# A change to a kernel

A Trainium2 kernel in raw Bass. Each change is traced through the code before it is run; then its result is given, and at the end why.

## The inputs

From the reference program:

~~~python
D_MODEL = 2048
BATCH = 1
SEQ = 256
DEPTH = 2
GRID_W = 64
CTX_LEN = 256
HEAD_DIM = 128
NORM_EPS = 1e-6
NA_HEADS = 8
NA_WIDTH = NA_HEADS * HEAD_DIM
NA_WIN_ROWS = 8
NA_WIN_COLS = 16
CONV_WIDTH = D_MODEL // 2
CONV_KERNEL = 31
EVEN_SPLITS = (NA_WIDTH, NA_WIDTH, NA_WIDTH, NA_WIDTH, CONV_WIDTH, CONV_WIDTH, CONV_WIDTH)
EVEN_IN = sum(EVEN_SPLITS)
EVEN_MIX = NA_WIDTH + CONV_WIDTH
GQA_HEADS = D_MODEL // HEAD_DIM
GQA_KV_HEADS = 4
GQA_GROUP = GQA_HEADS // GQA_KV_HEADS
GQA_WIDTH = GQA_HEADS * HEAD_DIM
GQA_KV_WIDTH = GQA_KV_HEADS * HEAD_DIM
ODD_SPLITS = (GQA_WIDTH, GQA_KV_WIDTH, GQA_KV_WIDTH, GQA_WIDTH)
ODD_IN = sum(ODD_SPLITS)
Q_BLOCK = 128
ROPE_THETA = 10000.0
N_EVEN = (DEPTH + 1) // 2
N_ODD = DEPTH // 2
kernel_name = "hybrid_natten_conformer_gqa_prefix_dit"
_drawn_inputs = setup_inputs
def setup_inputs(seed: int = 0) -> dict:
    key = jax.random.key(seed)
    ks = jax.random.split(key, 24)
    f32 = jnp.float32
    nrm = lambda k, shape, s: jax.random.normal(k, shape, f32) * s
    D = D_MODEL
    return {
        "x": nrm(ks[0], (BATCH, SEQ, D), 1.0),
        "c": nrm(ks[1], (BATCH, D), 1.0),
        "ctx": nrm(ks[2], (BATCH, CTX_LEN, D), 1.0),
        "c_ctx": nrm(ks[3], (D,), 1.0),
        "norm_g": 1.0 + nrm(ks[4], (DEPTH, D), 0.02),
        "w_mod": nrm(ks[5], (DEPTH, D, 3 * D), 0.5 * D ** -0.5),
        "b_mod": nrm(ks[6], (DEPTH, 3 * D), 0.02),
        "e_w_in": nrm(ks[7], (N_EVEN, D, EVEN_IN), D ** -0.5),
        "e_rpb": nrm(ks[8], (N_EVEN, NA_HEADS, 2 * NA_WIN_ROWS - 1, 2 * NA_WIN_COLS - 1), 0.02),
        "e_dw_w": nrm(ks[9], (N_EVEN, CONV_KERNEL, CONV_WIDTH), CONV_KERNEL ** -0.5),
        "e_dw_b": nrm(ks[10], (N_EVEN, CONV_WIDTH), 0.02),
        "e_ln_g": 1.0 + nrm(ks[11], (N_EVEN, CONV_WIDTH), 0.02),
        "e_ln_b": nrm(ks[12], (N_EVEN, CONV_WIDTH), 0.02),
        "e_w_out": nrm(ks[13], (N_EVEN, EVEN_MIX, D), EVEN_MIX ** -0.5),
        "o_w_in": nrm(ks[14], (N_ODD, D, ODD_IN), D ** -0.5),
        "o_q_norm": 1.0 + nrm(ks[15], (N_ODD, HEAD_DIM), 0.02),
        "o_k_norm": 1.0 + nrm(ks[16], (N_ODD, HEAD_DIM), 0.02),
        "o_w_out": nrm(ks[17], (N_ODD, GQA_WIDTH, D), GQA_WIDTH ** -0.5),
        "final_norm_g": 1.0 + nrm(ks[18], (D,), 0.02),
    }
def setup_inputs(seed=0):
    import zlib
    import numpy as np
    out = dict(_drawn_inputs(seed))
    spreads = {}
    factors = {'ctx': 3.198,
     'norm_g': 8.0,
     'b_mod': 5.998,
     'e_rpb': 8.0,
     'e_dw_b': 8.0,
     'e_ln_g': 8.0,
     'e_ln_b': 8.0,
     'o_q_norm': 8.0,
     'o_k_norm': 8.0,
     'final_norm_g': 2.84}
    for name, (base, spread) in spreads.items():
        noise = np.random.default_rng([zlib.crc32(name.encode()), seed]).standard_normal(out[name].shape)
        drawn = base * np.exp(spread * noise) if base else spread * noise
        out[name] = __import__('jax').numpy.asarray(drawn.astype(out[name].dtype))
    for name, factor in factors.items():
        out[name] = (out[name] * factor).astype(out[name].dtype)
    return out
~~~

## The kernel

This version passes the check below. Parts that the changes do not touch are left out, as marked.

~~~python
import concourse.bass as bass
from concourse import mybir
from contextlib import ExitStack
F32 = mybir.dt.float32
F32R = mybir.dt.float32r
ALU = mybir.AluOpType
ACT = mybir.ActivationFunctionType
AX = mybir.AxisListType
P = 128
D = 2048
KT = D // P
LAT = 256
CTX = 256
TOK = LAT + CTX
HEAD = 128
NA_HEADS = 8
CONV_TILES = 8
# ... lines 18 to 20 left out
GRID_W = 64
WIN_COLS = 16
RPB_ROWS, RPB_COLS = 15, 31
BIAS_ROWS = 6
BIAS_W = BIAS_ROWS * GRID_W
KV_HEADS = 4
# ... lines 27 to 30 left out
C_GB = 6 * (NA_HEADS - 1)
C_OUT0 = C_GB + CONV_TILES
C_KV = C_OUT0 + KT
C_QG = C_KV + 2 * KV_HEADS
C_OUT1 = C_QG + 2 * Q_HEADS
CHUNKS = C_OUT1 + KT
PAIRS = KT // 2
PAIR_UNITS = 8
# ... lines 39 to 41 left out
GROUP = 512
UNIT_KT = 3
UNITS = -(-KT // UNIT_KT)
# ... lines 45 to 53 stand in the diff
LN_G = 3 * KT
LN_B = LN_G + CONV_TILES
DW_B = LN_B + CONV_TILES
# ... lines 57 to 60 left out
def backbone(nc, xT, cond, w_mod_first, w_mod, b_mod, w_first, weights, prm, dw_w, rpb, rope, consts, mask, sel, out):
    with ExitStack() as ctx:
# ... lines 63 to 66 left out
        act_hi = sb("act_hi", [P, KT, TOK], F32R)
        act_lo = sb("act_lo", [P, KT, TOK], F32R)
        F = sb("F", [P, KT, TOK])
        w_raw = sb("w_raw", [P, 2, KT, P])
        w_hi = sb("w_hi", [P, 2, KT, P], F32R)
        w_lo = sb("w_lo", [P, 2, KT, P], F32R)
# ... lines 73 to 75 left out
        bmod = sb("bmod", [P, 96, 2])
        modc = sb("modc", [P, 96, 2])
        gain = sb("gain", [P, KT, 2])
# ... lines 79 to 81 left out
        ident, rot, ones, flip = kst[:, 0, :], kst[:, 1, :], kst[:, 2, :], kst[:, 3, :]
# ... lines 83 to 85 left out
        ring_flat = mod_ring[:].rearrange("p a b -> p (a b)")
        unit_slot = [ring_flat[:, UNIT_KT * GROUP * i:UNIT_KT * GROUP * (i + 1)] for i in range(2)]
# ... lines 88 to 94 left out
        def carve(at, *shape):
            n = 1
            for x in shape:
                n *= x
            v = arena[:, at:at + n]
            if len(shape) == 1:
                return v
            if len(shape) == 2:
                return v.rearrange("p (a b) -> p a b", a=shape[0])
            return v.rearrange("p (a b c) -> p a b c", a=shape[0], b=shape[1])
        xr = carve(0, 2, TOK)
        hbuf = carve(1024, 2, TOK)
        rs = carve(2048, TOK)
# ... lines 108 to 113 stand in the diff
        v_sb = carve(1024, TOK)
        vT = carve(1536, 4, P)
        prob = carve(2048, 3, TOK)
# ... lines 117 to 130 left out
        kT = carve(0, KV_HEADS, TOK)
        v1 = carve(2048, KV_HEADS, 4 * P)
# ... lines 133 to 135 left out
        t2 = carve(5632, TOK)
        rr = carve(6144, TOK)
        prob1 = carve(6656, 2, TOK)
# ... lines 139 to 144 stand in the diff
        first_ring = [(mod_ring[:, w] if w < MOD_RING else ring_more[:, w - MOD_RING]).rearrange("p (k c) -> p k c", k=2)
                      for w in range(PAIR_UNITS)]
# ... lines 147 to 149 left out
        ps = [ctx.enter_context(nc.psum_tensor(f"bank{b}", [P, 512], F32)) for b in range(8)]
        g_bank = ps[0:2]
        s_bank = ps[2:5]
        o_bank = ps[5]
        m_bank = ps[6]
# ... lines 155 to 162 left out
        d_unit = [sem(f"d_unit{i}") for i in range(2)]
# ... lines 164 to 168 left out
        lo_done = sem("lo_done")
        gemm_done = sem("gemm_done")
# ... lines 171 to 174 left out
        act_hi_done = sem("act_hi_done")
        act_lo_done = sem("act_lo_done")
# ... lines 177 to 184 left out
        modT_done = sem("modT_done")
        modc_ready = sem("modc_ready")
        mod_step = sem("mod_step")
# ... lines 188 to 194 left out
        xr_ready = sem("xr_ready")
# ... lines 196 to 203 left out
        v_ready = sem("v_ready")
        vT_done = sem("vT_done")
        vT_ready = sem("vT_ready")
# ... lines 207 to 217 left out
        mix_ready = sem("mix_ready")
# ... lines 219 to 232 left out
        vcur_ready = sem("vcur_ready")
        out_ready = sem("out_ready")
# ... lines 235 to 242 stand in the diff
        R_OUT0 = R_GB + CONV_TILES
        R_G = R_OUT0 + KT
        R_OUT1 = R_G + Q_HEADS
        @block.sync
        def _(sp):
            def load_w(n, s):
# ... lines 249 to 258 stand in the diff
                        sp.wait_ge(slice_lo, 2 * p + r - 3)
                    sp.dma_start(s_raw[2 * odd + r], w_first[2 * p + r]).then_inc(d_slice[2 * odd + r], 16)
            def load_pair(p, first=False):
# ... lines 262 to 265 left out
            def load_bias(i):
                if not (isinstance(i, int) and i == 0):
                    sp.wait_ge(bias_turned, i)
                for half in range(2):
                    at = (5 - half) * RPB_COLS + WIN_COLS - GRID_W
                    src = rpb[i, at:at + GRID_W].unsqueeze(1).unsqueeze(1)
# ... lines 272 to 288 left out
            sp.wait_ge(slice_lo, KT - 2)
            load_w(0, 0)
# ... lines 291 to 334 stand in the diff
                sp.wait_ge(out_ready, 4 * g + 4)
                sp.dma_start(out[:, 4 * g:4 * g + 4], F[:, 4 * g:4 * g + 4, LAT:TOK]).then_inc(d_out, 16)
            sp.wait_ge(d_out, 64)
        @block.tensor
        def _(pe):
            def gemm(n, s, width, ready=None, after=None):
                for q in range(4):
                    pe.wait_ge(lo_done, quarter(n, s, q))
                    for k in range(4 * q, 4 * q + 4):
                        if ready is not None:
                            pe.wait_ge(act_lo_done, ready + k + 1)
                        o = g_bank[s][:, 0:width]
                        nc.tensor.matmul(o, w_hi[:, s, k], act_hi[:, k, 0:width], start=(k == 0), stop=False)
                        nc.tensor.matmul(o, w_hi[:, s, k], act_lo[:, k, 0:width], start=False, stop=False)
                        last = nc.tensor.matmul(o, w_lo[:, s, k], act_hi[:, k, 0:width], start=False, stop=(k == KT - 1))
                    last.then_inc(gemm_done, 1)
                    if after and q in after:
                        after[q]()
            def group_turn(n, end, streams=2):
                pe.wait_ge(mod_step, end)
                pe.wait_ge(modc_ready, PAIRS + n)
# ... lines 356 to 362 stand in the diff
                for w in (2 * st, 2 * st + 1):
                    pe.wait_ge(d_mod[w], 16 * (p + 1))
                if st == 0 and not (isinstance(p, int) and p == 0):
                    pe.wait_ge(modrow_ready, p)
                for j in range(4):
                    last = nc.tensor.matmul(m_bank[32 * j:32 * j + 32, :], s32[:, 4 * st + j], first_ring[2 * st + j // 2][:, j % 2],
# ... lines 369 to 377 left out
            def bias_turn(i):
                pe.wait_ge(d_rpb, 32 * (i + 1))
                if isinstance(i, int) and i == 0:
                    pe.wait_ge(modc_ready, PAIRS)
                else:
                    pe.wait_ge(bias_masked, i)
                nc.tensor.matmul(t_bank[:, 0:BIAS_W], flip, bias_rev[:], start=True, stop=True).then_inc(bias_turned, 1)
# ... lines 385 to 432 left out
            def v_transpose(i):
                pe.wait_ge(v_ready, i + 1)
                for t in range(4):
                    last = nc.tensor.transpose(o_bank[:, P * t:P * t + P], v_sb[:, P * t:P * t + P], ident)
                last.then_inc(vT_done, 1)
            def p_transpose(i):
                pe.wait_ge(prob_ready, 4 * i + 4)
                for b in range(2):
                    for r in range(2):
                        at = LAT * b + P * r
                        nc.tensor.transpose(s_bank[0][:, at:at + P], prob[:, r, P * b:P * b + P], ident)
                for b in range(2):
                    for r in range(2):
                        nc.tensor.transpose(s_bank[1 + b][:, P * r:P * r + P], prob[:, r, LAT + P * b:LAT + P * b + P], ident)
                    for r in range(2):
                        last = nc.tensor.transpose(s_bank[1 + b][:, LAT + P * r:LAT + P * r + P],
                                                   prob[:, 2, CTX * r + P * b:CTX * r + P * b + P], ident)
                last.then_inc(pT_done, 1)
            def attend(i):
# ... lines 452 to 454 left out
                for b in range(2):
                    nc.tensor.matmul(o_bank[:], vT[:, 2 + b], probT[:, 1 + b], start=(b == 0), stop=False)
                for b in range(2):
                    last = nc.tensor.matmul(o_bank[:, 0:LAT], vT[:, b], probT[:, 0, LAT * b:LAT * b + LAT], start=False, stop=(b == 1))
                last.then_inc(pv_done, 1)
            def head(i, before=None):
                n = 3 * i - 3
                gemm(n, 0, TOK, after={1: lambda: bias_turn(i), **(before and {0: before[0], 2: before[1]} or {})})
                pe.wait_ge(dve_read, 2 * i + 1)
                gemm(n, 1, TOK, after=before and {2: before[2]})
                if before:
                    before[3]()
                pe.wait_ge(tb_ready, i + 1)
                gemm(n + 1, 0, TOK)
                pe.wait_ge(dve_read, 2 * i + 2)
                gemm(n + 1, 1, TOK)
                pe.wait_ge(qk_ready, 2 * i + 1)
                gemm(n + 2, 0, TOK, after={0: lambda: scores(i)})
                gemm(n + 2, 1, TOK, after={0: lambda: v_transpose(i), 1: lambda: group_turn(i - 1, group_base(i)),
                                             2: lambda: p_transpose(i)})
                attend(i)
            def scores_0():
                pe.wait_ge(tb_ready, 1)
                pe.wait_ge(v_ready, 1)
                pe.wait_ge(dve_read, 2)
                scores(0)
            def v_transpose_0():
                pe.wait_ge(dve_read, 3)
                v_transpose(0)
            pe.wait_ge(qk_ready, 1)
            head(1, before=[scores_0, v_transpose_0, lambda: p_transpose(0), lambda: attend(0)])
            with pe.Fori(2, NA_HEADS) as i:
                head(i)
            pe.wait_ge(conv_ready, 2 * CONV_TILES)
            sum_features(s1, TOK)
            pe.wait_ge(dve_read, R_GB - 1)
            gemm(C_GB // 2, 0, TOK)
# ... lines 492 to 500 left out
            group_turn(HEAD_GROUPS - 1, group_base(HEAD_GROUPS))
            def out0(j, first=False):
                for t in range(4):
# ... lines 504 to 534 stand in the diff
                    nc.tensor.matmul(s_bank[r][:], q_rope[:, P * r:P * r + P], kT[:, a // SHARE], start=True, stop=True).then_inc(scores_done, 1)
            def p_transpose1(a):
                pe.wait_ge(prob_ready, 4 * NA_HEADS + 2 * a + 2)
                for b in range(4):
                    for r in range(2):
                        at = LAT * (b % 2) + P * r
                        last = nc.tensor.transpose(s_bank[b // 2][:, at:at + P], prob1[:, r, P * b:P * b + P], ident)
                last.then_inc(pT_done, 1)
            def attend1(a):
# ... lines 544 to 547 left out
                for b in range(4):
                    last = nc.tensor.matmul(o_bank[:, 0:LAT], v_cur[:, P * b:P * b + P],
                                            pT1[:, b // 2, LAT * (b % 2):LAT * (b % 2) + LAT], start=(b == 0), stop=(b == 3))
                last.then_inc(pv_done, 1)
            def q_sums(j):
                pe.wait_ge(kg_ready, 2 * KV_HEADS + 2 * j + 2)
# ... lines 554 to 560 stand in the diff
                pe.wait_ge(dve_read, R_G + a + 1)
                gemm(C_QG // 2 + 1 + a, 1, LAT, after={0: lambda: q_sums(a + 1), 1: lambda: p_transpose1(a)})
# ... lines 563 to 566 left out
            with pe.Fori(0, KT // 2) as m:
                for s in range(2):
                    pe.wait_ge(dve_read, R_OUT1 + 2 * m + s - 1)
                    gemm(C_OUT1 // 2 + m, s, LAT, ready=3 * KT if s == 0 else None)
            pe.wait_ge(sq_added, 3 * KT)
# ... lines 572 to 594 stand in the diff
            for k in range(KT):
                if k % 4 == 0:
# ... lines 597 to 601 left out
            def pair_hi(g, odd):
                for r in range(2):
                    slot, k = 2 * odd + r, 4 * g + 2 * odd + r
# ... lines 605 to 660 left out
            split_hi(0, 1)
            exps(0)
            vT_out(0)
# ... lines 664 to 674 stand in the diff
                nc.scalar.activation(z2[:, s], zb[:, s], ACT.Identity, bias=par[:, LN_B:LN_B + CONV_TILES][:, bass.ds(i, 1)],
                                     scale=par[:, LN_G:LN_G + CONV_TILES][:, bass.ds(i, 1)]).then_inc(z2_ready, 1)
                act.wait_ge(z2_ready, i + 1)
                nc.scalar.activation(tz[:, s], z2[:, s], ACT.Tanh, scale=0.5).then_inc(tz_ready, 1)
            for i in range(CONV_TILES):
# ... lines 680 to 682 left out
                nc.scalar.activation(tz[:, i % 2], F[:, CONV_TILES + i], ACT.Square).then_inc(ln_sq, 1)
            gate_tanh(0, 0)
            root(ln_rs, 3, TOK, CONV_TILES * P)
# ... lines 686 to 699 stand in the diff
                    act.wait_ge(sq_added, KT + 2 * m + s - 1)
                    nc.scalar.activation(sq[:, s], F[:, 2 * m + s], ACT.Square).then_inc(sq_ready, 1)
# ... lines 702 to 725 stand in the diff
                nc.scalar.activation(ksq[:, 0:LAT], g_bank[0][:, 0:LAT], ACT.Square).then_inc(kg_ready, 1)
                nc.scalar.activation(kg[:, 0:LAT], g_bank[0][:, 0:LAT], ACT.Copy, scale=qscale[:]).then_inc(kg_ready, 1)
                split_hi(C_QG // 2 + j + 1, 0)
# ... lines 729 to 766 left out
        def _(dve):
# ... lines 768 to 778 left out
            def mod_rows(n, steps):
                dve.wait_ge(mod_used, steps)
# ... lines 781 to 792 stand in the diff
                            ins = nc.vector.tensor_scalar(o, w, s32[:, k, st:st + 1], None, ALU.mult)
                        else:
# ... lines 795 to 816 stand in the diff
            nc.vector.scalar_tensor_tensor(hbuf[:, 1], hbuf[:, 0], 1.0, silu, ALU.add, ALU.mult).then_inc(init_done, 1)
            dve.wait_ge(init_done, 1)
            nc.vector.tensor_scalar(silu, hbuf[:, 1], 0.5, None, ALU.mult).then_inc(s_ready, 1)
# ... lines 820 to 913 left out
            pT_out(0)
# ... lines 915 to 940 stand in the diff
            dve.wait_ge(ln_mean, 1)
            for i in range(CONV_TILES):
                nc.vector.tensor_tensor(F[:, CONV_TILES + i], F[:, CONV_TILES + i], ln_mu, ALU.subtract).then_inc(ln_centred, 1)
# ... lines 944 to 952 left out
            for g in range(CONV_TILES // 2):
# ... lines 954 to 960 stand in the diff
                    dve.wait_ge(mix_ready, NA_HEADS + i)
                    nc.vector.scalar_tensor_tensor(sg, tg, 1.0, g_bank[s][:], ALU.add, ALU.mult).then_inc(dve_read, 1)
# ... lines 963 to 966 left out
                    nc.vector.scalar_tensor_tensor(tile, z2[:, s], 0.25, sg, ALU.mult, ALU.mult).then_inc(mix_ready, 1)
            group_columns(HEAD_GROUPS - 1, REST + 4 * (HEAD_GROUPS - 1))
            dve.wait_ge(act_lo_done, 2 * KT)
# ... lines 970 to 976 stand in the diff
                    dve.wait_ge(gemm_done, quarter(C_OUT0 // 2 + 2 * j + t // 2, s, 3))
                    for stream in range(2):
                        t0 = LAT * stream
                        ins = nc.vector.scalar_tensor_tensor(F[:, k, t0:t0 + LAT], g_bank[s][:, t0:t0 + LAT],
# ... lines 981 to 1007 stand in the diff
                dve.wait_ge(kg_ready, 2 * j + 2)
                nc.vector.tensor_tensor(t1[:, 0:width], kg[:, 0:width], cos, ALU.mult).then_inc(rope_step, 1)
                dve.wait_ge(rot_done, j + 1)
                nc.vector.tensor_tensor(t2[:, 0:width], m_bank[:, 0:width], sin, ALU.mult).then_inc(rope_step, 1)
                dve.wait_ge(root_ready, 3 + j + 1)
                nc.vector.reciprocal(rr[:, 0:width], rr[:, 0:width]).then_inc(rr_ready, 1)
                dve.wait_ge(rope_step, 3 * j + 2)
                nc.vector.tensor_tensor(t1[:, 0:width], t1[:, 0:width], t2[:, 0:width], ALU.add).then_inc(rope_step, 1)
# ... lines 1016 to 1023 stand in the diff
                    nc.vector.tensor_reduce(neg_max[:, r:r + 1], s_bank[r][:], AX.X, ALU.max, negate=True).then_inc(max_ready, 1)
                if not (isinstance(a, int) and a == 0):
                    dve.wait_ge(pv_done, NA_HEADS + a)
# ... lines 1027 to 1071 left out
        def _(pool):
            def split_lo(n, s):
                for q in range(4):
# ... lines 1075 to 1085 stand in the diff
                    nc.gpsimd.tensor_tensor(act_lo[:, k, 0:t1_ - t0], F[:, k, t0:t1_], act_hi[:, k, 0:t1_ - t0], ALU.subtract).then_inc(act_lo_done, 1)
            def splits(first, end):
                with pool.Fori(first // 2, end // 2) as n:
                    for s in range(2):
                        split_lo(n, s)
            nc.gpsimd.memset(eps[:], EPS).then_inc(eps_ready, 1)
            def pair_lo(g, odd):
                for r in range(2):
                    slot = 2 * odd + r
# ... lines 1095 to 1102 left out
            with pool.Fori(1, PAIRS // 2) as g:
                for odd in range(2):
# ... lines 1105 to 1114 stand in the diff
def kernel(x, c, ctx, c_ctx, norm_g, w_mod, b_mod, e_w_in, e_rpb, e_dw_w, e_dw_b, e_ln_g, e_ln_b,
           e_w_out, o_w_in, o_q_norm, o_k_norm, o_w_out, final_norm_g):
# ... lines 1117 to 1127 left out
    wm = A(w_mod)
    first = wm[0, :, :2 * D].reshape(PAIR_UNITS, 2, P, 2, PAIRS, 2, P)[:, :, :, ::-1]
# ... lines 1130 to 1137 stand in the diff
    W = NA_HEADS * HEAD
    q, k, v, ga, ua, ub, gb = (W * n for n in range(7))
# ... lines 1140 to 1193 left out
~~~

## The check

Each version is built for the chip and then run in the instruction-level simulator with its race detector on. The run must end, and the outputs must be finite and agree with the reference within bounds. A version can fail by a data race, a semaphore race, a deadlock, NaN or inf, wrong values, a read of memory that it has not written, or a refusal by the build. The simulator fills memory that was never written with NaN and refuses most reads of bytes that still belong to an earlier tile.

## Change 1, to the kernel above

~~~diff
--- before.py
+++ after.py
@@ -45,9 +45,13 @@
 REST = 2 * KT
 GATE1 = 48 + 2 * KT
 BOTH = 2 * KT
+UNIT1_KT = 2
+UNITS1 = KT // UNIT1_KT
 STEP_0 = 3
 OUT_GROUPS = 4
 HEAD_GROUPS = NA_HEADS
+GROUPS = HEAD_GROUPS + OUT_GROUPS
+GATE_GROUPS = 4
 SLICE_SLOTS = 4
 SLICE = 6 * P
 G_NORM0, G_NORM1, G_FINAL = 0, KT, 2 * KT
@@ -108,6 +112,8 @@
         sq = carve(2560, 2, TOK)
         sqacc = carve(3584, TOK)
         xres = carve(4096, 2, TOK)
+        xr1 = carve(4096, 4, TOK)
+        hbuf1 = carve(6144, 4, TOK)
         ring_more = carve(5120, PAIR_UNITS - MOD_RING, MOD_COLS)
         q_sb = carve(0, TOK)
         k_sb = carve(512, TOK)
@@ -139,6 +145,7 @@
         pT1 = carve(7680, 2, TOK)
         q_rope = carve(8704, LAT)
         sg1 = carve(8960, LAT)
+        unit1_slot = [ring_flat[:, UNIT1_KT * GROUP:2 * UNIT1_KT * GROUP], carve(8192, UNIT1_KT * GROUP)]
         tg1 = mod_ring[:, 3, 0:LAT]
         v_cur = mod_ring[:, 2, 0:4 * P]
         v_raw = mod_ring[:, 3, 512:1024]
@@ -235,8 +242,8 @@
         block = ctx.enter_context(nc.Block())
         def group_base(n):
             return STEP_0 + BOTH * n
-        def out_base(j):
-            return STEP_0 + BOTH * HEAD_GROUPS + (BOTH + KT) * j
+        def gate_base(j):
+            return STEP_0 + BOTH * GROUPS + KT * j
         def quarter(n, s, q):
             return 8 * n + 4 * s + q + 1
         R_GB = 1 + 2 * NA_HEADS
@@ -249,10 +256,16 @@
                 if not (isinstance(n, int) and n == 0):
                     sp.wait_ge(lo_done, quarter(n - 1, s, 3))
                 sp.dma_start(w_raw[:, s], weights[2 * n + s]).then_inc(d_w[s], 16)
-            def load_unit(n, base, u, streams=2):
-                sp.wait_ge(mod_step, base + streams * UNIT_KT * (u - 1) if u >= 2 else base - 1 + u)
+            def load_unit(n, u):
+                sp.wait_ge(mod_step, group_base(n) + (2 * UNIT_KT * (u - 1) if u >= 2 else u - 1))
                 width = GROUP * min(UNIT_KT, KT - UNIT_KT * u)
                 sp.dma_start(unit_slot[u % 2][:, 0:width], w_mod[n, :, UNIT_KT * GROUP * u:UNIT_KT * GROUP * u + width]).then_inc(d_unit[u % 2], 16)
+            def load_unit1(j, u):
+                if isinstance(j, int) and j == 0 and u < 2:
+                    sp.wait_ge(mod_step, gate_base(0))
+                else:
+                    sp.wait_ge(mod_step, gate_base(j) + (UNIT1_KT * (u - 1) if u >= 1 else -UNIT1_KT))
+                sp.dma_start(unit1_slot[u % 2], w_mod[GROUPS + j, :, UNIT1_KT * GROUP * u:UNIT1_KT * GROUP * (u + 1)]).then_inc(d_unit[u % 2], 16)
             def load_slices(p, first=False, odd=0):
                 for r in range(2):
                     if not first:
@@ -291,44 +304,58 @@
             sp.wait_ge(slice_lo, KT)
             load_w(0, 1)
             for u in range(2):
-                load_unit(0, group_base(0), u)
-            with sp.Fori(1, NA_HEADS) as i:
+                load_unit(0, u)
+            def load_head(i, first=False):
                 load_bias(i)
                 for j in range(6):
                     load_w(3 * i - 3 + j // 2 + 1, j % 2)
-                    if j < UNITS - 2:
-                        load_unit(i - 1, group_base(i - 1), j + 2)
-                    else:
-                        load_unit(i, group_base(i), j + 2 - UNITS)
+                    if not first:
+                        load_unit(i - 1 + (j + 2) // UNITS, (j + 2) % UNITS)
+                if first:
+                    for j in range(6):
+                        load_unit(i - 1 + (j + 2) // UNITS, (j + 2) % UNITS)
+            load_head(1, first=True)
+            with sp.Fori(2, NA_HEADS) as i:
+                load_head(i)
             for j in range(CONV_TILES):
                 load_w(C_GB // 2 + j // 2 + 1, j % 2)
                 if 1 <= j < UNITS - 1:
-                    load_unit(HEAD_GROUPS - 1, group_base(HEAD_GROUPS - 1), j + 1)
+                    load_unit(HEAD_GROUPS - 1, j + 1)
                 elif j >= UNITS:
-                    load_unit(HEAD_GROUPS, out_base(0), j - UNITS)
+                    load_unit(HEAD_GROUPS, j - UNITS)
             sp.wait_ge(act_lo_done, 2 * KT)
             for s in range(2):
                 sp.dma_start(xres[:, s], xT[:, s]).then_inc(d_res[s], 16)
             def load_out0(j, last=False):
-                n, both, one = HEAD_GROUPS + 2 * j, out_base(j), out_base(j) + BOTH
                 for t in range(4):
                     load_w(C_OUT0 // 2 + 2 * j + t // 2 + 1, t % 2)
                     if not (last and t >= 2):
                         sp.wait_ge(dve_read, R_OUT0 + 4 * j + t + 1)
                         sp.dma_start(xres[:, t % 2], xT[:, 4 * j + t + 2]).then_inc(d_res[t % 2], 16)
-                    for u in ((2, 3), (4, 5), (), ())[t]:
-                        load_unit(n, both, u)
-                    for u in ((), (0,), (1, 2, 3), (4, 5))[t]:
-                        load_unit(n + 1, one, u, streams=1)
-                    if t == 3 and not last:
-                        for u in range(2):
-                            load_unit(n + 2, out_base(j + 1), u)
+                    for u in ((2,), (3,), (4, 5), (6, 7))[t]:
+                        if u < UNITS:
+                            load_unit(HEAD_GROUPS + j, u)
+                        elif not last:
+                            load_unit(HEAD_GROUPS + j + 1, u - UNITS)
             with sp.Fori(0, OUT_GROUPS - 1) as j:
                 load_out0(j)
             load_out0(OUT_GROUPS - 1, last=True)
-            sp.wait_ge(mod_step, out_base(OUT_GROUPS))
+            for u in range(2):
+                load_unit1(0, u)
             sp.dma_start(rope_t, rope).then_inc(d_rope, 16)
-            with sp.Fori(C_KV // 2 + 1, CHUNKS // 2) as n:
+            def load_kv(j, last=False):
+                for s in range(2):
+                    load_w(C_KV // 2 + 1 + j, s)
+                    for u in range(3 * s + 2, 3 * s + 5):
+                        load_unit1(j, u)
+                if not last:
+                    for u in range(2):
+                        load_unit1(j + 1, u)
+            load_kv(0)
+            with sp.Fori(1, KV_HEADS - 1) as j:
+                load_kv(j)
+            load_kv(KV_HEADS - 1, last=True)
+            with sp.Fori(C_QG // 2 + 1, CHUNKS // 2) as n:
                 for s in range(2):
                     load_w(n, s)
             for g in range(4):
@@ -356,7 +383,8 @@
                 for f in range(GROUP // P):
                     for st in range(streams):
                         src = mod_acc[:, st] if streams == 2 else modrow[:]
-                        last = nc.tensor.matmul(m_bank[:, streams * f + st:streams * f + st + 1], src[:, P * f:P * f + P], ones[:, 0:1],
+                        bank = m_bank if streams == 2 else s_bank[2]
+                        last = nc.tensor.matmul(bank[:, streams * f + st:streams * f + st + 1], src[:, P * f:P * f + P], ones[:, 0:1],
                                                 start=True, stop=True)
                 last.then_inc(modT_done, 1)
             def pair_step(p, st):
@@ -504,31 +532,46 @@
                     pe.wait_ge(dve_read, R_OUT0 + 4 * j + t - 1)
                     gemm(C_OUT0 // 2 + 2 * j + t // 2, t % 2, TOK, ready=KT if first and t == 0 else None)
                     if t == 1 and not first:
-                        group_turn(HEAD_GROUPS + 2 * j - 1, out_base(j), streams=1)
-                    if t == 3:
-                        group_turn(HEAD_GROUPS + 2 * j, out_base(j) + BOTH)
+                        group_turn(HEAD_GROUPS + j - 1, group_base(HEAD_GROUPS + j))
             out0(0, first=True)
             with pe.Fori(1, OUT_GROUPS) as j:
                 out0(j)
+            group_turn(GROUPS - 1, group_base(GROUPS))
             pe.wait_ge(sq_added, 2 * KT)
             sum_features(sqacc, TOK)
-            group_turn(HEAD_GROUPS + 2 * OUT_GROUPS - 1, out_base(OUT_GROUPS), streams=1)
             pe.wait_ge(dve_read, R_G)
-            with pe.Fori(0, KV_HEADS) as j:
-                def v_transpose1():
-                    pe.wait_ge(v_ready, NA_HEADS + j + 1)
-                    pe.wait_ge(vT_ready, NA_HEADS + j)
-                    pe.wait_ge(mix_ready, 2 * NA_HEADS)
-                    for t in range(4):
-                        last = nc.tensor.transpose(o_bank[:, P * t:P * t + P], v_raw[:, P * t:P * t + P], ident)
-                    last.then_inc(vT_done, 1)
-                gemm(C_KV // 2 + j, 0, TOK, ready=2 * KT)
-                gemm(C_KV // 2 + j, 1, TOK, after={0: v_transpose1})
+            def gate_turn(j):
+                group_turn(GROUPS + j, gate_base(j + 1), streams=1)
+            def v_transpose1(j):
+                pe.wait_ge(v_ready, NA_HEADS + j + 1)
+                pe.wait_ge(vT_ready, NA_HEADS + j)
+                pe.wait_ge(mix_ready, 2 * NA_HEADS)
+                for t in range(4):
+                    last = nc.tensor.transpose(o_bank[:, P * t:P * t + P], v_raw[:, P * t:P * t + P], ident)
+                last.then_inc(vT_done, 1)
+            def k_sums(j):
                 pe.wait_ge(root_ready, 3 + j)
                 pe.wait_ge(kg_ready, 2 * j + 2)
                 pe.wait_ge(roped, j + 1)
                 nc.tensor.matmul(t_bank[:], ones, ksq, start=True, stop=True).then_inc(ss_done, 1)
                 nc.tensor.matmul(m_bank[:], rot, kg, start=True, stop=True).then_inc(rot_done, 1)
+            for k in range(KT):
+                q = k // 4
+                for s in range(2):
+                    if k % 4 == 0:
+                        pe.wait_ge(lo_done, quarter(C_KV // 2, s, q))
+                    pe.wait_ge(act_lo_done, 2 * KT + k + 1)
+                    nc.tensor.matmul(g_bank[s][:], w_hi[:, s, k], act_hi[:, k], start=(k == 0), stop=False)
+                    nc.tensor.matmul(g_bank[s][:], w_hi[:, s, k], act_lo[:, k], start=False, stop=False)
+                    last = nc.tensor.matmul(g_bank[s][:], w_lo[:, s, k], act_hi[:, k], start=False, stop=(k == KT - 1))
+                    if k % 4 == 3:
+                        last.then_inc(gemm_done, 1)
+            k_sums(0)
+            v_transpose1(0)
+            with pe.Fori(1, KV_HEADS) as j:
+                gemm(C_KV // 2 + j, 0, TOK, after={1: lambda: gate_turn(j - 1)})
+                gemm(C_KV // 2 + j, 1, TOK, after={0: lambda: v_transpose1(j)})
+                k_sums(j)
             def scores1(a):
                 pe.wait_ge(roped, 1 + KV_HEADS + a + 1)
                 for r in range(2):
@@ -554,7 +597,7 @@
                 pe.wait_ge(roped, 1 + KV_HEADS + j)
                 nc.tensor.matmul(t_bank[:, 0:LAT], ones, ksq[:, 0:LAT], start=True, stop=True).then_inc(ss_done, 1)
                 nc.tensor.matmul(m_bank[:, 0:LAT], rot, kg[:, 0:LAT], start=True, stop=True).then_inc(rot_done, 1)
-            gemm(C_QG // 2, 0, LAT)
+            gemm(C_QG // 2, 0, LAT, after={1: lambda: gate_turn(KV_HEADS - 1)})
             gemm(C_QG // 2, 1, LAT, after={0: lambda: q_sums(0)})
             with pe.Fori(0, Q_HEADS - 1) as a:
                 gemm(C_QG // 2 + 1 + a, 0, LAT, after={0: lambda: scores1(a)})
@@ -572,23 +615,24 @@
             sum_features(sqacc[:, 0:LAT], LAT)
         @block.scalar
         def _(act):
-            def split_hi(n, s):
+            def split_hi(n, s, together=False):
                 act.wait_ge(d_w[s], 16 * (n + 1))
                 for q in range(4):
                     if not (isinstance(n, int) and n == 0):
-                        act.wait_ge(gemm_done, quarter(n - 1, s, q))
+                        act.wait_ge(gemm_done, 8 * (n - 1) + 2 * q + s + 1 if together else quarter(n - 1, s, q))
                     nc.scalar.activation(w_hi[:, s, 4 * q:4 * q + 4], w_raw[:, s, 4 * q:4 * q + 4], ACT.Copy).then_inc(hi_done, 1)
             def root(dst, n, width, count):
                 act.wait_ge(sum_done, n)
                 nc.scalar.activation(dst, t_bank[:, 0:width], ACT.Sqrt, bias=eps[:], scale=1.0 / count).then_inc(root_ready, 1)
             def norm_tile(layer, k, s):
+                x, h = (xr, hbuf) if layer == 0 else (xr1, hbuf1)
                 act.wait_ge(xr_ready, KT * layer + k + 1)
-                nc.scalar.activation(hbuf[:, s, LAT:TOK], xr[:, s, LAT:TOK], ACT.Identity,
+                nc.scalar.activation(h[:, s, LAT:TOK], x[:, s, LAT:TOK], ACT.Identity,
                                      bias=modc[:, 48 * layer:48 * layer + KT, 1][:, bass.ds(k, 1)],
                                      scale=gain[:, :, 1][:, bass.ds(k, 1)]).then_inc(h_ctx, 1)
                 act.wait_ge(h_ctx, KT * layer + k + 1)
                 act.wait_ge(h_lat, KT * layer + k + 1)
-                nc.scalar.activation(act_hi[:, k], hbuf[:, s], ACT.Copy).then_inc(act_hi_done, 1)
+                nc.scalar.activation(act_hi[:, k], h[:, s], ACT.Copy).then_inc(act_hi_done, 1)
             act.wait_ge(d_cond, 16)
             act.wait_ge(eps_ready, 1)
             nc.scalar.activation(hbuf[:, 0], s32[:], ACT.Tanh, scale=0.5).then_inc(cond_tanh, 1)
@@ -664,11 +708,12 @@
             head(1, before=lambda: pT_out(0))
             with act.Fori(2, NA_HEADS) as i:
                 head(i)
-            def gate_tanh(g, s):
+            def gate_tanh(g, s, split=True):
                 act.wait_ge(gemm_done, quarter(C_GB // 2 + g, s, 3))
                 act.wait_ge(dve_read, R_GB + 2 * g + s)
                 nc.scalar.activation(tg, g_bank[s][:], ACT.Tanh, scale=0.5).then_inc(tg_ready, 1)
-                split_hi(C_GB // 2 + g + 1, s)
+                if split:
+                    split_hi(C_GB // 2 + g + 1, s)
             def gate_norm(g, s):
                 i = 2 * g + s
                 act.wait_ge(z_ready, i + 1)
@@ -686,14 +731,24 @@
             gate_norm(0, 0)
             gate_tanh(0, 1)
             gate_norm(0, 1)
-            with act.Fori(1, CONV_TILES // 2) as g:
+            with act.Fori(1, CONV_TILES // 2 - 1) as g:
                 for s in range(2):
                     gate_tanh(g, s)
                     gate_norm(g, s)
-            act.wait_ge(gemm_done, 4 * C_OUT0)
-            act.wait_ge(mix_ready, 2 * NA_HEADS)
-            with act.Fori(0, KT) as k:
+            g = CONV_TILES // 2 - 1
+            gate_tanh(g, 0)
+            gate_norm(g, 0)
+            gate_norm(g, 1)
+            for q in range(3):
+                act.wait_ge(gemm_done, quarter(C_GB // 2 + g, 1, q))
+                for k in range(4 * q, 4 * q + 4):
+                    act.wait_ge(mix_ready, k + 1)
+                    nc.scalar.activation(act_hi[:, k], F[:, k], ACT.Copy).then_inc(act_hi_done, 1)
+            gate_tanh(g, 1, split=False)
+            for k in range(12, KT):
+                act.wait_ge(mix_ready, k + 1)
                 nc.scalar.activation(act_hi[:, k], F[:, k], ACT.Copy).then_inc(act_hi_done, 1)
+            split_hi(C_OUT0 // 2, 1)
             with act.Fori(0, KT // 2) as m:
                 for s in range(2):
                     act.wait_ge(dve_read, R_OUT0 + 2 * m + s + 1)
@@ -702,24 +757,32 @@
                     split_hi(C_OUT0 // 2 + m + 1, s)
             root(rs, 4, TOK, D)
             act.wait_ge(gain_ready, PAIRS + 1)
-            with act.Fori(0, KT // 2) as m:
-                for s in range(2):
-                    norm_tile(1, 2 * m + s, s)
+            with act.Fori(0, KT // 4) as m:
+                for s in range(4):
+                    norm_tile(1, 4 * m + s, s)
             def head_root(j, width):
                 act.wait_ge(ss_done, j + 1)
                 nc.scalar.activation(rr[:, 0:width], t_bank[:, 0:width], ACT.Sqrt, bias=eps[:], scale=1.0 / HEAD).then_inc(root_ready, 1)
-            with act.Fori(0, KV_HEADS) as j:
-                act.wait_ge(gemm_done, quarter(C_KV // 2 + j, 0, 3))
+            def kv_out(j, together=False):
+                act.wait_ge(gemm_done, 8 * (C_KV // 2 + j) + 7 if together else quarter(C_KV // 2 + j, 0, 3))
                 nc.scalar.activation(v_raw, g_bank[0][:], ACT.Copy).then_inc(v_ready, 1)
-                split_hi(C_KV // 2 + j + 1, 0)
-                act.wait_ge(vT_done, NA_HEADS + j + 1)
-                nc.scalar.activation(v1[:, j], o_bank[:], ACT.Copy).then_inc(vT_ready, 1)
+                if not together:
+                    split_hi(C_KV // 2 + j + 1, 0)
+                    act.wait_ge(vT_done, NA_HEADS + j + 1)
+                    nc.scalar.activation(v1[:, j], o_bank[:], ACT.Copy).then_inc(vT_ready, 1)
                 act.wait_ge(gemm_done, quarter(C_KV // 2 + j, 1, 3))
                 act.wait_ge(roped, j + 1)
                 nc.scalar.activation(ksq, g_bank[1][:], ACT.Square).then_inc(kg_ready, 1)
                 nc.scalar.activation(kg, g_bank[1][:], ACT.Copy, scale=par[:, K_NORM:K_NORM + 1]).then_inc(kg_ready, 1)
+                if together:
+                    split_hi(C_KV // 2 + j + 1, 0, together=True)
+                    act.wait_ge(vT_done, NA_HEADS + j + 1)
+                    nc.scalar.activation(v1[:, j], o_bank[:], ACT.Copy).then_inc(vT_ready, 1)
                 head_root(j, TOK)
-                split_hi(C_KV // 2 + j + 1, 1)
+                split_hi(C_KV // 2 + j + 1, 1, together=together)
+            kv_out(0, together=True)
+            with act.Fori(1, KV_HEADS) as j:
+                kv_out(j)
             def q_out(j):
                 act.wait_ge(gemm_done, quarter(C_QG // 2 + j, 0, 3))
                 act.wait_ge(roped, 1 + KV_HEADS + j)
@@ -781,12 +844,9 @@
                 if not (isinstance(n, int) and n == 0):
                     dve.wait_ge(modT_done, n)
                 nc.vector.tensor_copy(modrow[:], m_bank[:]).then_inc(modrow_ready, 1)
-            def mod_unit(n, base, u, streams=2, free=None):
-                dve.wait_ge(d_unit[u % 2], 16 * (UNITS // 2 * n + u // 2 + 1))
-                if u == 0:
-                    dve.wait_ge(modT_done, PAIRS + (n if free is None else free))
-                for k in range(UNIT_KT * u, min(UNIT_KT * u + UNIT_KT, KT)):
-                    w = unit_slot[u % 2][:, GROUP * (k % UNIT_KT):GROUP * (k % UNIT_KT) + GROUP]
+            def sums(u, size, slot, base, streams):
+                for k in range(size * u, min(size * u + size, KT)):
+                    w = slot[:, GROUP * (k % size):GROUP * (k % size) + GROUP]
                     for st in range(streams):
                         o = mod_acc[:, st] if streams == 2 else modrow[:]
                         if k == 0:
@@ -795,22 +855,36 @@
                             dve.wait_ge(mod_step, base + streams * (k - 1) + st + 1)
                             ins = nc.vector.scalar_tensor_tensor(o, w, s32[:, k, st:st + 1], o, ALU.mult, ALU.add)
                         ins.then_inc(mod_step, 1)
+            def mod_unit(n, u):
+                dve.wait_ge(d_unit[u % 2], 16 * (UNITS // 2 * n + u // 2 + 1))
+                if u == 0:
+                    dve.wait_ge(modT_done, PAIRS + n)
+                sums(u, UNIT_KT, unit_slot[u % 2], group_base(n), 2)
+            def gate_units(j):
+                for u in range(UNITS1):
+                    dve.wait_ge(d_unit[u % 2], 16 * (UNITS // 2 * GROUPS + UNITS1 // 2 * j + u // 2 + 1))
+                    if u == 0:
+                        dve.wait_ge(modT_done, PAIRS + GROUPS + j)
+                    sums(u, UNIT1_KT, unit1_slot[u % 2], gate_base(j), 1)
+            def gate_columns(j):
+                group_columns(GROUPS + j, GATE1 + 4 * j, streams=1)
             def group_columns(n, at, streams=2):
                 dve.wait_ge(modT_done, PAIRS + n + 1)
-                tiles_4 = slice(0, streams)
-                nc.vector.tensor_tensor(modc[:, bass.ds(at, 4), tiles_4], m_bank[:, 0:4 * streams].rearrange("p (f s) -> p f s", f=4),
-                                        bmod[:, bass.ds(at, 4), tiles_4], ALU.add).then_inc(modc_ready, 1)
+                bank = m_bank if streams == 2 else s_bank[2]
+                nc.vector.tensor_tensor(modc[:, bass.ds(at, 4), 0:streams], bank[:, 0:4 * streams].rearrange("p (f s) -> p f s", f=4),
+                                        bmod[:, bass.ds(at, 4), 0:streams], ALU.add).then_inc(modc_ready, 1)
             def gains(at, norm, width):
                 g = par[:, bass.ds(norm, width)].unsqueeze(2).to_broadcast([P, width, 2])
                 dst = norm - G_NORM1 if isinstance(norm, int) and norm >= G_NORM1 else norm
                 nc.vector.scalar_tensor_tensor(gain[:, bass.ds(dst, width), :], modc[:, bass.ds(at, width), :], 1.0, g,
                                                ALU.add, ALU.mult).then_inc(gain_ready, 1)
             def norm_tile(layer, k, s, first=False):
+                x, h, slots = (xr, hbuf, 2) if layer == 0 else (xr1, hbuf1, 4)
                 if not first:
-                    dve.wait_ge(act_lo_done, 2 * KT * layer + k - 1)
-                nc.vector.tensor_tensor(xr[:, s], F[:, k], rs, ALU.mult).then_inc(xr_ready, 1)
+                    dve.wait_ge(act_lo_done, 2 * KT * layer + k + 1 - slots)
+                nc.vector.tensor_tensor(x[:, s], F[:, k], rs, ALU.mult).then_inc(xr_ready, 1)
                 dve.wait_ge(xr_ready, KT * layer + k + 1)
-                nc.vector.tensor_scalar(hbuf[:, s, 0:LAT], xr[:, s, 0:LAT], gain[:, :, 0][:, bass.ds(k, 1)],
+                nc.vector.tensor_scalar(h[:, s, 0:LAT], x[:, s, 0:LAT], gain[:, :, 0][:, bass.ds(k, 1)],
                                         modc[:, 48 * layer:48 * layer + KT, 0][:, bass.ds(k, 1)], ALU.mult, ALU.add).then_inc(h_lat, 1)
             dve.wait_ge(cond_tanh, 1)
             silu = s32[:].rearrange("p k c -> p (k c)")
@@ -915,26 +989,34 @@
             conv(0, CONV_TAPS // 2, CONV_TAPS)
             conv_sum(0)
             mix(0)
-            def head(i):
-                base = group_base(i - 1)
-                for u in range(4):
-                    mod_unit(i - 1, base, u)
+            def head(i, first=False):
+                if not first:
+                    for u in range(4):
+                        mod_unit(i - 1, u)
                 dve.wait_ge(gemm_done, quarter(3 * i - 3, 1, 3))
                 glu(i, g_bank[1])
                 bias(i)
                 dve.wait_ge(dve_read, 2 * i + 2)
                 dve.wait_ge(dwc_ready, i + 1)
                 conv(i, 0, CONV_TAPS // 2)
-                mod_unit(i - 1, base, 4)
+                if not first:
+                    mod_unit(i - 1, 4)
                 conv(i, CONV_TAPS // 2, CONV_TAPS)
                 conv_sum(i)
-                mod_unit(i - 1, base, 5)
+                if not first:
+                    mod_unit(i - 1, 5)
                 softmax(i)
                 pT_out(i)
-                group_columns(i - 1, REST + 4 * (i - 1))
+                if not first:
+                    group_columns(i - 1, REST + 4 * (i - 1))
                 gate(i, g_bank[1])
                 mix(i)
-            with dve.Fori(1, NA_HEADS) as i:
+                if first:
+                    for u in range(6):
+                        mod_unit(i - 1, u)
+                    group_columns(i - 1, REST + 4 * (i - 1))
+            head(1, first=True)
+            with dve.Fori(2, NA_HEADS) as i:
                 head(i)
             dve.wait_ge(sum_done, 2)
             nc.vector.tensor_scalar(ln_mu, t_bank[:], 1.0 / (CONV_TILES * P), None, ALU.mult).then_inc(ln_mean, 1)
@@ -954,7 +1036,7 @@
                 for s in range(2):
                     i = 2 * g + s
                     if i < UNITS:
-                        mod_unit(HEAD_GROUPS - 1, group_base(HEAD_GROUPS - 1), i)
+                        mod_unit(HEAD_GROUPS - 1, i)
                     tile = F[:, CONV_TILES:KT][:, i]
                     nc.vector.tensor_tensor(zb[:, s], tile, ln_rs, ALU.mult).then_inc(z_ready, 1)
                     dve.wait_ge(tg_ready, NA_HEADS + i + 1)
@@ -970,7 +1052,6 @@
             clear_sums(2)
             dve.wait_ge(modc_ready, PAIRS + KT // 4)
             def residual(j, first=False):
-                n, both, one = HEAD_GROUPS + 2 * j, out_base(j), out_base(j) + BOTH
                 for t in range(4):
                     k, s = 4 * j + t, t % 2
                     dve.wait_ge(d_res[s], 16 * (2 * j + t // 2) + 16)
@@ -981,27 +1062,23 @@
                                                              modc[:, 2 * KT:3 * KT, stream][:, bass.ds(k, 1)], xres[:, s, t0:t0 + LAT],
                                                              ALU.mult, ALU.add)
                     ins.then_inc(dve_read, 1)
-                    for u in ((0, 1, 2), (3, 4, 5), (), ())[t]:
-                        mod_unit(n, both, u, free=n if first else n - 1)
-                    for u in ((), (), (0, 1, 2), (3, 4, 5))[t]:
-                        mod_unit(n + 1, one, u, streams=1, free=n)
                     add_square(KT + k, s, TOK)
                     if t == 1 and not first:
-                        group_columns(n - 1, GATE1 + 4 * (j - 1), streams=1)
-                    if t == 3:
-                        group_columns(n, REST + 4 * (HEAD_GROUPS + j))
+                        group_columns(HEAD_GROUPS + j - 1, REST + 4 * (HEAD_GROUPS + j - 1))
+                    for u in ((0, 1), (2, 3), (4, 5), ())[t]:
+                        mod_unit(HEAD_GROUPS + j, u)
             residual(0, first=True)
             with dve.Fori(1, OUT_GROUPS) as j:
                 residual(j)
-            dve.wait_ge(modc_ready, PAIRS + HEAD_GROUPS + 2 * OUT_GROUPS - 1)
+            group_columns(GROUPS - 1, REST + 4 * (GROUPS - 1))
+            dve.wait_ge(modc_ready, PAIRS + GROUPS)
             gains(48 + KT, G_NORM1, KT)
             inverse_root(rs, 3)
             dve.wait_ge(rs_ready, 3)
             dve.wait_ge(gain_ready, PAIRS + 1)
-            group_columns(HEAD_GROUPS + 2 * OUT_GROUPS - 1, GATE1 + 4 * (OUT_GROUPS - 1), streams=1)
-            with dve.Fori(0, KT // 2) as m:
-                for s in range(2):
-                    norm_tile(1, 2 * m + s, s)
+            with dve.Fori(0, KT // 4) as m:
+                for s in range(4):
+                    norm_tile(1, 4 * m + s, s)
             dve.wait_ge(d_rope, 16)
             def rotate(dst, j, width):
                 cos, sin = rope_t[:, 0, 0:width], rope_t[:, 1, 0:width]
@@ -1016,8 +1093,13 @@
                 dve.wait_ge(rope_step, 3 * j + 3)
                 dve.wait_ge(rr_ready, j + 1)
                 nc.vector.tensor_tensor(dst, t1[:, 0:width], rr[:, 0:width], ALU.mult).then_inc(roped, 1)
-            with dve.Fori(0, KV_HEADS) as j:
+            gate_units(0)
+            with dve.Fori(0, KV_HEADS - 1) as j:
                 rotate(kT[:, j], j, TOK)
+                gate_columns(j)
+                gate_units(j + 1)
+            rotate(kT[:, KV_HEADS - 1], KV_HEADS - 1, TOK)
+            gate_columns(KV_HEADS - 1)
             def softmax1(a):
                 for r in range(2):
                     dve.wait_ge(scores_done, 4 * NA_HEADS + 2 * a + r + 1)
@@ -1075,11 +1157,11 @@
                     pool.wait_ge(hi_done, quarter(n, s, q))
                     nc.gpsimd.tensor_tensor(w_lo[:, s, 4 * q:4 * q + 4], w_raw[:, s, 4 * q:4 * q + 4],
                                             w_hi[:, s, 4 * q:4 * q + 4], ALU.subtract).then_inc(lo_done, 1)
-            def norm_lo(layer):
-                with pool.Fori(0, KT // 2) as m:
-                    for s in range(2):
-                        pool.wait_ge(act_hi_done, 2 * KT * layer + 2 * m + s + 1)
-                        nc.gpsimd.tensor_tensor(act_lo[:, 2 * m + s], hbuf[:, s], act_hi[:, 2 * m + s], ALU.subtract).then_inc(act_lo_done, 1)
+            def norm_lo():
+                with pool.Fori(0, KT // 4) as m:
+                    for s in range(4):
+                        pool.wait_ge(act_hi_done, 2 * KT + 4 * m + s + 1)
+                        nc.gpsimd.tensor_tensor(act_lo[:, 4 * m + s], hbuf1[:, s], act_hi[:, 4 * m + s], ALU.subtract).then_inc(act_lo_done, 1)
             def mix_lo(n, t0, t1_):
                 with pool.Fori(0, KT) as k:
                     pool.wait_ge(act_hi_done, KT * n + k + 1)
@@ -1105,10 +1187,12 @@
                     pair_lo(g, odd)
             split_lo(0, 0)
             split_lo(0, 1)
-            splits(2, C_OUT0 + 2)
+            splits(2, C_OUT0)
+            split_lo(C_OUT0 // 2, 0)
             mix_lo(1, 0, TOK)
+            split_lo(C_OUT0 // 2, 1)
             splits(C_OUT0 + 2, C_KV + 2)
-            norm_lo(1)
+            norm_lo()
             splits(C_KV + 2, C_OUT1 + 2)
             mix_lo(3, LAT, TOK)
             splits(C_OUT1 + 2, CHUNKS)
@@ -1130,8 +1214,6 @@
     first = first.transpose(4, 0, 2, 1, 5, 3, 6).reshape(PAIRS * PAIR_UNITS, P, 2, 512)
     rest = np.concatenate([wm[0, :, 2 * D:], wm[1]], 1)
     rest = rest.reshape(KT, P, D * 4 // GROUP, GROUP).transpose(2, 1, 0, 3).reshape(D * 4 // GROUP, P, KT * GROUP)
-    gates1 = HEAD_GROUPS + OUT_GROUPS
-    rest = rest[[*range(HEAD_GROUPS)] + [n for j in range(OUT_GROUPS) for n in (HEAD_GROUPS + j, gates1 + j)]]
     bmod = np.repeat(tiles(A(b_mod).reshape(-1))[:, :, None], 2, axis=2)
     def chunk(w, col):
         return A(w)[:, col:col + P].reshape(KT, P, P).transpose(1, 0, 2)
~~~

### Trace

1. Hunks in order.
- Constants: `UNIT1_KT = 2`, `UNITS1 = 8`, `GROUPS = 12`.
- Carves: `xr1` 4096..6143, `hbuf1` 6144..8191, and `unit1_slot` at `ring_flat` 1024..2047 and arena 8192..9215.
- `out_base` becomes `gate_base(j) = 3 + 32*12 + 16*j`.
- SP: `load_unit`, new `load_unit1`, `load_head` with `first`, `load_out0`, `load_kv`.
- PE: one-stream turns use `s_bank[2]`. `out0` turns move, the first KV gemm interleaves both slots, and `gate_turn` is added.
- ACT: `together` counts, four-slot norm tiles, conv tail reordered, `kv_out`.
- DVE: `sums`, `gate_units`, `gate_columns`, `head(1, first=True)`, residual, KV loop.
- Pool: `norm_lo` on four slots, `split_lo` order around `mix_lo(1)`. Host: `rest` keeps natural order.

2. Host order against columns. `rest` has 16 groups: 4 for the first layer's gate and 12 for layer 1. Group n goes to `REST + 4 * n`, so group 11 lands at 76..79. Gates 12..15 go to `GATE1 + 4*j` = 80..95. Indices agree.

3. `load_unit` slots. For u = 2 the wait is `group_base(n) + 6`, which is unit 0 consumed (3 k, 2 streams). For u = 5 it is base + 24, units 0..3 consumed. For the next group u = 0 waits base − 1; unit 4 ended at base − 2. u = 1 waits base, so unit 5 is consumed. These free the right slots.

4. `load_unit1`. (0,0) and (0,1) wait `gate_base(0)` = 387, all 12 groups summed, so the overlap with both old unit slots is over. u = 2 waits +2, u = 7 waits +12 (units 0..5). (1,0) waits base(1) − 2, unit 6 done; (1,1) waits base(1), unit 7 done. DVE expects `16 * (36 + 4*j + u//2 + 1)`, and 3 loads per slot times 12 groups is 36. The counts match.

5. Norm tiles in layer 1. DVE waits `act_lo_done` at 32 + k + 1 − 4. At k = 0 this is 29; at k = 4 it is 33, meaning Pool has finished `hbuf1[:, 0]` of k = 0; at k = 15 it is 44, which frees slot 3 of k = 11. ACT's read of `xr1` precedes its `act_hi_done`, which precedes that. `xr1` covers `xres`, whose last reader is the DVE residual; ACT waits for its `dve_read` before the Square that raises `sq_ready`, and DVE waits for that in `add_square` before it writes `xr1`. Closed.

6. Interleaved first KV gemm. At quarter q the increments arrive s = 0 then s = 1, so slot s finishes q at 8n + 2q + s + 1. `split_hi(..., together=True)` waits exactly that, and `kv_out(0)` waits 8n + 7 for slot 0 and 8n + 8 for slot 1. Correct.

7. Conv tail on ACT. For q = 0..2 the copies into `act_hi` wait on quarter q of the last `g_bank[1]` gemm, and k ≤ 11 needs `mix_ready` 12, i.e. conv tile 3. `gate_norm(3, 1)` waits only `z_ready` 8, which DVE raises before it waits for the tanh. No cycle. Quarter 3 is copied after `gate_tanh` has waited for it.

8. KV phase cycle question. DVE runs `gate_units(0)`, `rotate(0)`, then `gate_columns(0)`, which needs `gate_turn(0)` inside the gemm of C_KV//2 + 1, slot 0. That turn needs `mod_step` at `gate_base(1)`, already met by `gate_units(0)`; SP's loads of units 2..7 need only earlier steps and layer-entry weights. The gemm's weights need ACT's `kv_out(0)`, which does not wait for `gate_columns`. `gate_turn(3)` falls in `gemm(C_QG // 2, 0)`, after `gate_units(3)`. `s_bank[2]` reuse is held by `modc_ready, PAIRS + n`. Open order found: none.

9. Head 1 on DVE. With `first=True` the order is `glu(1)`, `bias(1)`, `conv`, `conv_sum(1)`, `softmax(1)`, `pT_out(1)`, `gate(1, g_bank[1])`, `mix(1)`, and only then `for u in range(6): mod_unit(i - 1, u)` and `group_columns(0, ...)`. Formerly all six units of group 0 stood before `pT_out(1)`.

Does PE's head 1 still ask for group 0 earlier? The PE `head` is printed and no hunk touches it: `gemm(n + 2, 1, TOK, after={0: lambda: v_transpose(i), 1: lambda: group_turn(i - 1, group_base(i)), 2: lambda: p_transpose(i)})`. It is called as `head(1, before=[...])`. So for i = 1, after quarter 1, PE runs `group_turn(0, group_base(1))`, whose first line is `pe.wait_ge(mod_step, end)` with end = 3 + 32 = 35.

10. Value of `mod_step` at that point. `STEP_0` is 3 and units begin from there. `ins.then_inc(mod_step, 1)` in `sums` is the source of the next 32. None of group 0's units has run, so the value is 3. PE stands at `mod_step >= 35`.

What DVE needs from PE: `pT_out(1)` evacuates the transposes made by `p_transpose(1)`, which sits after quarter 2 of that same gemm, behind the stuck wait. The body of `pT_out` is left out, but `p_transpose` raises `pT_done`, and a copy of its result cannot precede it without being unordered. Independently, `gate(1, g_bank[1])` takes the result of this gemm, whose quarters 2 and 3 are also behind the wait, and `mix(1)` takes the attention output from `attend(1)`, later still.

11. Can another engine break it? SP's `load_head(1, first=True)` issues six `load_w` calls and then `load_unit(0, 2)`, waiting `mod_step` 9. Units 0 and 1 are already loaded, but DVE has not reached the code that consumes them. ACT and Pool do not raise `mod_step` in any printed line. The sequence is in straight-line code on every engine, so the cycle does not depend on timing.

12. Weighing. The count work, slot reuse and KV phase hold. The certain fault is met in head 1: PE waits for group 0's sums before transposing the probabilities, while DVE waits for those transposes before summing group 0. Neither queue can pass its head instruction, so this should end in a deadlock, before any of the layer-1 changes run. The only unseen support is the wait inside `pT_out`, `gate` and `mix`, and each consumes data that PE has not made.

Verdict before the run: it deadlocks (chance of passing: 3 in 100).

### Result

The version deadlocked.

~~~text
DeadlockException: Deadlock detected!
simulate(): machine quiescent with 11 timeline(s) still parked — deadlock:
  Core 0: PE waits for DVE, DVE waits for PE.
  The program has branches, so an instruction said to be still to come may never run.
  Core 0: PE is stuck at I-1569 (EventSemaphore, just before kernel.py:387): mod_step (Sem146) is 3 and must be >= 35. DVE I-5405 (TensorScalarPtr, kernel.py:853) would add 1, but comes 6 instructions after I-5396, where DVE is stuck; 191 more instructions would add to it.
  Core 0: DVE is stuck at I-5396 (TensorCopy, kernel.py:973): pT_done (Sem172) is 1 and must be >= 2. PE I-1603 (Matmult, kernel.py:476) would add 1, but comes 32 instructions after I-1569, where PE is stuck; 3 more instructions would add to it.
  Core 0: PL is stuck at I-7157 (TensorTensor, kernel.py:1158): hi_done (Sem127) is 28 and must be >= 29. ACT I-4134 (Activation, kernel.py:623) would add 1, but comes 3 instructions after I-4129, where ACT is stuck; 99 more instructions would add to it.
  Core 0: 
~~~

## Trying a fix

Steps 9 and 10 found this: PE holds at `mod_step` 3, needing 35, in `group_turn(0, ...)`. DVE holds in head 1 at `pT_done` 1, needing 2, behind which its group 0 sums now stand. The repair must put that one turn after `attend(1)`, keeping the deferred sums.

~~~diff
--- before.py
+++ after.py
@@ -499,7 +499,9 @@
                 pe.wait_ge(qk_ready, 2 * i + 1)
                 gemm(n + 2, 0, TOK, after={0: lambda: scores(i)})
-                gemm(n + 2, 1, TOK, after={0: lambda: v_transpose(i), 1: lambda: group_turn(i - 1, group_base(i)),
-                                             2: lambda: p_transpose(i)})
+                turn = lambda: group_turn(i - 1, group_base(i))
+                gemm(n + 2, 1, TOK, after={0: lambda: v_transpose(i), 2: lambda: p_transpose(i), **({} if before else {1: turn})})
                 attend(i)
+                if before:
+                    turn()
             def scores_0():
                 pe.wait_ge(tb_ready, 1)
~~~

PE now gives DVE the transposes, the gate product and the attention output of head 1 before it asks for `mod_step` 35. DVE can then sum group 0, with SP loading units 2 to 5 as slots free, and `group_columns(0, ...)` gets its turn before head 2. Counts stay the same. The risks are a wait in the left-out parts of `gate` or `mix`, and a fault in the reordered conv tail or layer 1, which this run never reached. Chance of passing: 83 in 100.

The patched version passed the check.

The run confirms that the deadlock is gone and that nothing behind it fails in the simulator; the patched version was not run on a chip. The patch cures the fault and keeps the deferred sums. PE now waits for group 0's sums before head 2's first gemm, which does not need them. No hunk was tested alone.

## Why change 1 failed

Two in-order queues deadlock when each waits for an increment that stands behind the other's wait, and nothing else supplies it. This rule comes from the code and the message. Before the change DVE summed all of group 0 ahead of `pT_out(1)`, so PE's turn could stand before `p_transpose(1)`. A chip would hang too: the Trainium skill's page on debugging hangs lists an unsatisfiable set of semaphore waits as a cause (not run).

The trace in hindsight. The forecast was right; steps 9 and 10 decided it.

Two steps are false in part, without effect. Step 11 says that the code is straight-line "on every engine", but Pool splits head 1's weights, all but the first pair of chunks, inside the loop of `splits(2, C_OUT0)`; only PE and DVE form the cycle, and both run head 1 outside a loop. Step 7 says `gate_norm(3, 1)` "waits only `z_ready` 8". It also has `act.wait_ge(z2_ready, i + 1)`, which is 8 and is met by its own activation just before, so no cycle arises.

The wait inside `pT_out` was inferred from left-out lines in step 10, and the result settles it. What step 10 says of `gate` and `mix` rests on left-out bodies too. The failing run stopped in head 1, so it tests none of the layer-1 steps 4, 5, 6 and 8; the pass of the patched version agrees with them.

To carry over. When increments are moved later in one engine's queue, here by peeling off a loop trip, find every wait on them in the other queues, and check that nothing which the moved work now follows depends, directly or through another engine, on instructions behind that wait.
